# A change to a kernel

A Trainium2 kernel in Tile. Each change is traced through the code before it is run; then its result is given, and at the end why.

## The inputs

From the reference program:

~~~python
D_MODEL = 1024
BATCH = 1
SEQ = 1024
DEPTH = 1
ML_HEADS = 4
ML_HEAD_DIM = 256
ML_W = ML_HEADS * ML_HEAD_DIM
ML_CHUNK = 64
SC_W = D_MODEL
CONV_K = 3
SB_HEADS = 16
SB_HEAD_DIM = 64
SB_W = SB_HEADS * SB_HEAD_DIM
SB_BLOCK = 128
N_BRANCH = 3
D_FF = 4 * D_MODEL
EPS = 1e-6
SPLIT_SIZES = (ML_W, ML_W, ML_W, ML_W, ML_HEADS, ML_HEADS,
               SC_W, SC_W, SC_W,
               SB_W, SB_W, SB_W,
               D_MODEL, D_MODEL, D_MODEL)
N_IN = sum(SPLIT_SIZES)
kernel_name = "hybrid_mlstm_shortconv_stickbreaking_block"
_drawn_inputs = setup_inputs
def setup_inputs(seed: int = 0) -> dict:
    key = jax.random.key(seed)
    ks = jax.random.split(key, 16)
    nrm = jax.random.normal
    x = nrm(ks[0], (BATCH, SEQ, D_MODEL), jnp.float32)
    norm_mix_g = 1.0 + 0.02 * nrm(ks[1], (DEPTH, D_MODEL), jnp.float32)
    w_in = nrm(ks[2], (DEPTH, D_MODEL, N_IN), jnp.float32) * D_MODEL ** -0.5
    b_if = jnp.concatenate([
        0.1 * nrm(ks[3], (DEPTH, ML_HEADS), jnp.float32),
        jnp.linspace(3.0, 6.0, ML_HEADS, dtype=jnp.float32)[None, :]
        + 0.1 * nrm(ks[4], (DEPTH, ML_HEADS), jnp.float32)], axis=-1)
    ml_norm_g = 1.0 + 0.02 * nrm(ks[5], (DEPTH, ML_W), jnp.float32)
    conv_w = nrm(ks[6], (DEPTH, CONV_K, SC_W), jnp.float32) * CONV_K ** -0.5
    w_ml_proj = nrm(ks[7], (DEPTH, ML_W, D_MODEL), jnp.float32) * ML_W ** -0.5
    w_sc_proj = nrm(ks[8], (DEPTH, SC_W, D_MODEL), jnp.float32) * SC_W ** -0.5
    w_sb_proj = nrm(ks[9], (DEPTH, SB_W, D_MODEL), jnp.float32) * SB_W ** -0.5
    w_out = nrm(ks[10], (DEPTH, D_MODEL, D_MODEL), jnp.float32) * D_MODEL ** -0.5
    norm_mlp_g = 1.0 + 0.02 * nrm(ks[11], (DEPTH, D_MODEL), jnp.float32)
    w_up = nrm(ks[12], (DEPTH, D_MODEL, D_FF), jnp.float32) * D_MODEL ** -0.5
    w_down = nrm(ks[13], (DEPTH, D_FF, D_MODEL), jnp.float32) * D_FF ** -0.5
    norm_final_g = 1.0 + 0.02 * nrm(ks[14], (D_MODEL,), jnp.float32)
    return {"x": x, "norm_mix_g": norm_mix_g, "w_in": w_in, "b_if": b_if,
            "ml_norm_g": ml_norm_g, "conv_w": conv_w, "w_ml_proj": w_ml_proj,
            "w_sc_proj": w_sc_proj, "w_sb_proj": w_sb_proj, "w_out": w_out,
            "norm_mlp_g": norm_mlp_g, "w_up": w_up, "w_down": w_down,
            "norm_final_g": norm_final_g}
def setup_inputs(seed=0):
    import zlib
    import numpy as np
    out = dict(_drawn_inputs(seed))
    spreads = {}
    factors = {'ml_norm_g': 6.076, 'norm_mlp_g': 3.568, 'norm_final_g': 2.872}
    for name, (base, spread) in spreads.items():
        noise = np.random.default_rng([zlib.crc32(name.encode()), seed]).standard_normal(out[name].shape)
        drawn = base * np.exp(spread * noise) if base else spread * noise
        out[name] = __import__('jax').numpy.asarray(drawn.astype(out[name].dtype))
    for name, factor in factors.items():
        out[name] = (out[name] * factor).astype(out[name].dtype)
    return out
~~~

## The kernel

This version passes the check below. Parts that the changes do not touch are left out, as marked.

~~~python
from collections import deque
from contextlib import ExitStack
import concourse.bass as bass
import concourse.tile as tile
from concourse import mybir
from concourse.masks import make_identity
from concourse._compat import with_exitstack
F32 = mybir.dt.float32
F32R = mybir.dt.float32r
AF = mybir.ActivationFunctionType
ALU = mybir.AluOpType
PSUM = bass.MemoryType.PSUM
DRAM = bass.MemoryType.DRAM
P = 128
S = 1024
D = 1024
KO = D // P
FF = 4096
EPS = 1e-6
GW = 516
WW = 1056
WP = WW // 2
C_Q, C_K, C_V, C_O = 0, 1024, 2048, 3072
C_SCB, C_SCC, C_SCU = 4104, 5128, 6152
C_SBQ, C_SBK, C_SBV = 7176, 8200, 9224
C_GML, C_GSC, C_GSB = 10248, 11272, 12296
N_R, N_F = 64, 23
N_RAW, N_HI, N_LO, N_SM = 2, 5, 5, 160
GROUPS = ((0, 1), (2, 3), (4, 5, 6, 7))
AHEAD = 2000
NSC = 8
# ... lines 32 to 50 left out
):
    nc = tc.nc
    x, out = x[0], out[0]
    w_in, w_out, w_up, w_down = w_in[0], w_out[0], w_up[0], w_down[0]
    w_ml_proj, w_sc_proj, w_sb_proj = w_ml_proj[0], w_sc_proj[0], w_sb_proj[0]
    cp = ctx.enter_context(tc.tile_pool(name="cp", bufs=1))
    pp = ctx.enter_context(tc.tile_pool(name="pp", bufs=1, space=PSUM))
    dr = ctx.enter_context(tc.tile_pool(name="dr", bufs=1, space=DRAM))
    owner = {}
    class Ring:
        def __init__(self, tiles, tag):
            self.tag, self.tiles = tag, list(tiles)
            self.free = deque(tiles)
            for t in tiles:
                owner[id(t)] = self
        def get(self):
            assert self.free, self.tag
            return self.free.popleft()
        def carve(self, tag, n):
            return Ring([self.get() for _ in range(n)], tag)
        def absorb(self, *rings):
            for r in rings:
                for t in r.tiles:
                    owner[id(t)] = self
                self.free.extend(r.free)
    def free(*ts):
        for t in ts:
            owner[id(t)].free.append(t)
    def ring(pool, tag, n, shape, dt):
        return Ring([pool.tile(shape, dt, tag=f"{tag}{i}", name=f"{tag}{i}") for i in range(n)], tag)
    ring_r = ring(cp, "gr", N_R, [P, GW], F32R)
    ring_f = ring(cp, "gf", N_F, [P, GW], F32)
    ring_wr = ring(cp, "wr", N_RAW, [P, WW], F32)
# ... lines 84 to 87 left out
    def g(name):
        return rings[name].get()
    def plan(base, **counts):
        for n, c in counts.items():
            rings[n] = base.carve(n, c)
    def unplan(base, *names):
        base.absorb(*[rings.pop(n) for n in names])
    smalls = cp.tile([P, N_SM], F32, tag="smalls", name="smalls")
    small_at = [0]
    def small(n=1):
        o = small_at[0] if small_at[0] + n <= N_SM else 0
        small_at[0] = o + n
        return smalls[:, o:o + n]
    def f32(ap):
        return ap.bitcast(F32)
    mm = nc.tensor.matmul
    def mm3(ps, lh, ll, rh, rl, start, stop, chain=False):
        mm(ps, lh, rh, start=start, stop=False, skip_group_check=chain)
        mm(ps, lh, rl, start=False, stop=False, skip_group_check=chain)
        mm(ps, ll, rh, start=False, stop=stop, skip_group_check=chain)
    def split(hi, lo, src, scale=None):
        if scale is None:
            nc.scalar.activation(hi, src, AF.Copy)
            nc.vector.tensor_tensor(lo, src, f32(hi), ALU.subtract)
        else:
            nc.scalar.activation(hi, src, AF.Copy, scale=scale)
            nc.vector.scalar_tensor_tensor(lo, src, scale, f32(hi), ALU.mult, ALU.subtract)
    def load_split(src, k, parts):
        raw = ring_wr.get()
        n = k * src.shape[-1]
        dst = raw[:, :n]
        nc.sync.dma_start(dst if k == 1 else dst.rearrange("p (k c) -> p k c", k=k), src)
        w = n // len(parts)
        for i, (hi, lo) in enumerate(parts):
            split(hi[:, :w], lo[:, :w], raw[:, i * w:(i + 1) * w])
        free(raw)
    def load_w(w, k0, k, c0, n, kp):
        parts = [(ring_wh.get(), ring_wl.get()) for _ in range(k // kp)]
        load_split(w[k0 * P:(k0 + k) * P, c0:c0 + n].rearrange("(k p) c -> p k c", p=P), k, parts)
        return parts
    def dense_ws(w, c0, rhs, evac):
        parts = load_w(w, 0, KO, c0, P, 4)
# ... lines 130 to 138 left out
        for p in parts:
            free(*p)
    def dense_as(c0, n, evac, order=range(8), parts=None):
        parts = parts or load_w(w_in, 0, 4, c0, n, 2) + load_w(w_in, 4, 4, c0, n, 2)
        for tt in order:
# ... lines 144 to 155 left out
    ident = cp.tile([P, P], F32, tag="ident", name="ident")
    make_identity(nc, ident)
    gmix = cp.tile([P, KO], F32, tag="gmix", name="gmix")
    gml = cp.tile([P, KO], F32, tag="gml", name="gml")
    cw = cp.tile([P, 3, KO], F32, tag="cw", name="cw")
    bif = cp.tile([P, 8], F32, tag="bif", name="bif")
    mhalf = cp.tile([P, 4], F32, tag="mhalf", name="mhalf")
    one_c = cp.tile([P, 1], F32, tag="one_c", name="one_c")
    nc.vector.memset(mhalf, -0.5)
    nc.vector.memset(one_c, 1.0)
    def rstd_of(dst, ssq, n, w=1):
        ms = small(4)
        nc.vector.tensor_scalar(ms[:, :w], ssq, 1.0 / n, EPS, ALU.mult, ALU.add)
        nc.gpsimd.tensor_tensor(dst, ms[:, :w], mhalf[:, :w], ALU.pow)
    plan(banks, tp=2)
    hT = [[None, None] for _ in range(KO)]
    xs = [None] * 8
    def load_x(tt):
        xs[tt] = [ring_f.get(), ring_f.get()]
        for c in range(2):
            eng = nc.scalar if c and tt == 0 else nc.sync
            eng.dma_start(xs[tt][c][:, :512], x[tt * P:(tt + 1) * P, c * 512:(c + 1) * 512])
# ... lines 178 to 191 left out
        for tt in grp:
# ... lines 193 to 220 left out
        for tt in grp:
            free(*xs[tt])
    yml_d = [dr.tile([P, S], F32, tag=f"yml{i}", name=f"yml{i}") for i in range(8)]
    ysc_d = [dr.tile([P, S], F32, tag=f"ysc{i}", name=f"ysc{i}") for i in range(8)]
    ysb_d = [dr.tile([P, S], F32, tag=f"ysb{i}", name=f"ysb{i}") for i in range(8)]
    mb_d = [dr.tile([4, 512], F32, tag=f"mb{i}", name=f"mb{i}") for i in range(2)]
    dec_d = dr.tile([4, 4], F32, tag="decd", name="decd")
    colq = cp.tile([P, 8, 4, 4], F32, tag="colq", name="colq")
    decb = cp.tile([P, 4, 4], F32, tag="decb", name="decb")
    gcol = cp.tile([P, 8, 8], F32, tag="gcol", name="gcol")
# ... lines 231 to 278 left out
        def ev_o(tt, ps):
            if tt % 2 == 0:
                st["e"][tt // 2] = g("e")
            e = st["e"][tt // 2][:, (tt % 2) * 256:(tt % 2 + 1) * 256]
            if h == 3:
                nc.vector.tensor_tensor(gcol[:, tt, :], ps[:, 256:264], bif, ALU.add)
            nc.vector.tensor_scalar(e, ps[:, 0:256], -1.0, 87.0, ALU.mult, ALU.min)
            nc.scalar.activation(e, e, AF.Exp)
# ... lines 287 to 289 left out
        def ev_q(j):
            def f(th, ps):
                hi, lo = g("q"), g("q")
                split(hi[:, :512], lo[:, :512], ps)
                st["q"][j][th] = (hi, lo)
            return f
        def ev_k(j):
            def f(th, ps):
                k = g("k32")
                hi, lo = g("k"), g("k")
                nc.scalar.activation(k[:, :512], ps, AF.Copy, scale=0.0625)
                split(hi[:, :512], lo[:, :512], k[:, :512])
                st["k"][j][th] = (hi, lo)
                st["k32"][j][th] = k
            return f
        def ev_v(tt, ps):
            v = g("v")
            split(v[:, 0:256], v[:, 258:514], ps[:, :256])
            nc.gpsimd.memset(f32(v[:, 256:257]), 1.0)
            nc.gpsimd.memset(f32(v[:, 257:258]), 0.0)
            nc.gpsimd.memset(f32(v[:, 514:516]), 0.0)
            st["v"][tt] = v
# ... lines 312 to 436 left out
    def sb_v(j4):
        vt = [None] * 8
        def ev(tt, ps):
            v = g("V")
            v4 = v[:, 0:512].rearrange("p (a b d) -> p a b d", a=2, b=4)
            p4 = ps[:, 0:256].rearrange("p (a b d) -> p a b d", a=2, b=2)
            split(v4[:, :, 0::3, :], v4[:, :, 1:3, :], p4)
            vt[tt] = v
        dense_as(C_SBV + j4 * 256, 256, ev, range(7, -1, -1))
        return vt
    def sb_qk(p):
        Q = [[None, None], [None, None]]
        T = [[None, None] for _ in range(4)]
        def ev_q(th, ps):
            a, b = g("Q"), g("Q")
            A, B = slice(0, 64), slice(64, 128)
            r = slice(0, 512)
            nc.scalar.activation(a[A, r], ps[A, :], AF.Copy)
            nc.scalar.activation(b[B, r], ps[B, :], AF.Copy)
            nc.vector.tensor_tensor(a[B, r], ps[A, :], f32(a[A, r]), ALU.subtract)
            nc.vector.tensor_tensor(b[A, r], ps[B, :], f32(b[B, r]), ALU.subtract)
            Q[0][th], Q[1][th] = a, b
        def ev_k(th, ps):
            t1, t2, t3, t4 = [g("T") for i in range(4)]
            A, B = slice(0, 64), slice(64, 128)
# ... lines 462 to 557 left out
    BANK = (0, 2, 0, 1, 0, 1, 0)
    FIRST = (True, True, False, True, False, False, False)
    ORDER = (0, 3, 2, 1, 4, 5, 6)
    def move(src, dst, n=None):
        ts = [src.free.popleft() for _ in range(len(src.free) if n is None else n)]
        for t in ts:
            owner[id(t)] = dst
        dst.tiles.extend(ts)
        dst.free.extend(ts)
        return ts
    def pool_tt(dst, a, b, op):
        nc.gpsimd.tensor_tensor(dst[:, :512], a[:, :512], b[:, :512], op)
    def left(get, a11, a12, a21, a22):
        s1, s2, s3, s4 = [get() for _ in range(4)]
        pool_tt(s1, a21, a22, ALU.add)
        pool_tt(s2, s1, a11, ALU.subtract)
        pool_tt(s3, a11, a21, ALU.subtract)
        pool_tt(s4, a12, s2, ALU.subtract)
        return (a11, a12, s2, s1, s3, s4, a22), (s1, s2, s3, s4)
    def right(get, b11, b12, b21, b22):
        t1, t2, t3, t4 = [get() for _ in range(4)]
        pool_tt(t1, b12, b11, ALU.subtract)
        pool_tt(t2, b22, t1, ALU.subtract)
        pool_tt(t3, b22, b12, ALU.subtract)
        pool_tt(t4, b21, t2, ALU.subtract)
        return (b11, b21, t2, t1, t3, b22, t4), (t1, t2, t3, t4)
    def blocks_load(w, c0, get):
        a = [[None, None], [None, None]]
        for k in range(2):
            for n in range(2):
                q = get()
                a[n][k] = q
                nc.sync.dma_start(q[:, :512].rearrange("p (k c) -> p k c", k=4),
                                  w[k * 512:(k + 1) * 512, c0 + n * P:c0 + (n + 1) * P]
                                  .rearrange("(k p) c -> p k c", p=P))
        return a
    def w_part(wts, src):
        wh, wl = wts.get(), wts.get()
        split(wh[:, :512], wl[:, :512], src[:, :512])
        return wh, wl
    t_d = [[dr.tile([P, 512], F32, tag=f"td{i}_{k}", name=f"td{i}_{k}") for k in range(4)] for i in range(4)]
    def sums_h(k, ring):
        b11, b12, b21, b22 = [ring.get() for _ in range(4)]
        for t, (hi, lo) in zip((b11, b12, b21, b22), (hT[k][0], hT[k][1], hT[4 + k][0], hT[4 + k][1])):
            pool_tt(t, f32(hi), f32(lo), ALU.add)
        for i, (d, p, q) in enumerate(((b11, b12, b11), (b12, b22, b12), (b22, b22, b11), (b21, b21, b22))):
            pool_tt(d, p, q, ALU.subtract)
            nc.sync.dma_start(t_d[i][k], d[:, :512])
        free(b11, b12, b21, b22)
    def sc_unit(ct):
        cs, zs = [None, None], [None, None]
        def ev_c(th, ps):
            cs[th] = g("sc")
            nc.scalar.activation(cs[th][:, :512], ps, AF.Copy)
        def ev_u(th, ps):
            z = g("sc")
            zs[th] = z
            if th == 0:
                nc.gpsimd.memset(z[:, 0:2], 0.0)
            else:
                nc.gpsimd.tensor_copy(z[:, 0:2], zs[0][:, 512:514])
            nc.vector.tensor_tensor(z[:, 2:514], cs[th][:, :512], ps, ALU.mult)
            t = cs[th]
            nc.vector.tensor_scalar(t[:, :512], z[:, 2:514], cw[:, 2, ct:ct + 1], None, ALU.mult)
            nc.vector.scalar_tensor_tensor(t[:, :512], z[:, 1:513], cw[:, 1, ct:ct + 1], t[:, :512], ALU.mult, ALU.add)
            nc.vector.scalar_tensor_tensor(t[:, :512], z[:, 0:512], cw[:, 0, ct:ct + 1], t[:, :512], ALU.mult, ALU.add)
            if th == 1:
                free(*zs)
        def ev_b(th, ps):
            t = cs[th]
            nc.vector.tensor_tensor(t[:, :512], t[:, :512], ps, ALU.mult)
            nc.sync.dma_start(ysc_d[ct][:, th * 512:(th + 1) * 512], t[:, :512])
            free(t)
        return [(C_SCC + ct * P, ev_c), (C_SCU + ct * P, ev_u), (C_SCB + ct * P, ev_b)]
    def free_all(a):
        for r in a:
            for hl in r:
                free(*hl)
    merged = [[None, None] for _ in range(KO)]
    mhl = [[None, None] for _ in range(KO)]
    sg_d = [[[dr.tile([P, 512], F32, tag=f"sg{b}_{i}_{t}", name=f"sg{b}_{i}_{t}") for t in range(2)] for i in range(KO)]
            for b in range(3)]
    plan(banks, acc=2, z=2, av=2)
    plan(ring_r, q=8, k=8, v=8, ph=4, ks=2, C=2)
    plan(ring_f, e=4, k32=4, nmb=2, C32=1, ft=8, sc=4)
    for h in (3, 0, 1, 2):
        st = ml_proj(h)
        with tc.high_priority(offset=AHEAD):
            ml_attn(h, st)
        sums_h(h, rings["sc"])
    unplan(ring_r, "q", "k", "v", "ph", "ks", "C")
    unplan(ring_f, "e", "k32", "nmb", "C32", "ft")
    plan(ring_r, Q=6, T=10, V=8, ah=8)
    plan(ring_f, u=6, be=10, yo=2, avt=1)
    conv = [u for ct in range(NSC) for u in sc_unit(ct)]
    vt = None
    for p in range(8):
        if p % 2 == 0:
            vt = sb_v(p // 2)
        Q, T = sb_qk(p)
        with tc.high_priority(offset=AHEAD):
            sb_attn(p, Q, T, vt)
        if p % 2 == 1:
            free(*vt[::-1])
        for c0, ev in conv[len(conv) * p // 8:len(conv) * (p + 1) // 8]:
            dense_ws(w_in, c0, hT, ev)
    for ct in range(2):
        def ev_g(th, ps):
            t = g("sc")
            nc.scalar.activation(t[:, :512], ps, AF.Sigmoid)
            nc.sync.dma_start(sg_d[0][ct][th], t[:, :512])
            free(t)
        dense_ws(w_in, C_GML + ct * P, hT, ev_g)
    unplan(ring_r, "Q", "T", "V", "ah")
    unplan(ring_f, "u", "be", "yo", "avt", "sc")
    unplan(banks, "z", "av", "acc", "tp")
    plan(banks, p=8)
    hB = [None] * 7
    hB[0], hB[1], hB[5] = [hT[k][0] for k in range(4)], [hT[4 + k][0] for k in range(4)], [hT[4 + k][1] for k in range(4)]
    for i, d in ((3, 0), (2, 2), (4, 1), (6, 3)):
        hB[i] = []
        for k in range(4):
            hi, lo = ring_r.get(), ring_r.get()
            nc.sync.dma_start(f32(lo[:, :512]), t_d[d][k])
            nc.scalar.activation(hi[:, :512], f32(lo[:, :512]), AF.Copy)
            nc.vector.tensor_tensor(lo[:, :512], f32(lo[:, :512]), f32(hi[:, :512]), ALU.subtract)
            hB[i].append((hi, lo))
    quarters = Ring([t[:, o:o + 512] for t in ring_wr.tiles for o in (0, 528)], "q")
    own_q = move(ring_f, quarters, 4)
    wts = Ring(ring_wh.tiles + ring_wl.tiles, "wts")
    for k in range(4):
        free(*hT[k][1])
    own_w = move(ring_r, wts)
    def unit(c0, off=0, last=None):
        a = blocks_load(w_in, c0, quarters.get)
        parts, made = left(ring_f.get, a[0][0], a[0][1], a[1][0], a[1][1])
        bank = [None] * 3
        s = {}
        o = slice(off, off + 512)
        for i in ORDER:
            wh, wl = w_part(wts, parts[i])
            if FIRST[i]:
                bank[BANK[i]] = g("p")
            ps = bank[BANK[i]]
            for k in range(4):
                ks = slice(k * P, (k + 1) * P)
                rh, rl = hB[i][k]
                mm3(ps, wh[:, ks], wl[:, ks], rh[:, :512], rl[:, :512], FIRST[i] and k == 0, k == 3, True)
            free(wh, wl)
            if i in (0, 2, 3):
                s[i] = ring_f.get()
                nc.scalar.activation(s[i][:, o], ps, AF.Copy)
            elif i == 6:
                s[6] = ring_f.get()
                nc.scalar.activation(s[6][:, o], ps, last or AF.Copy)
                free(ps)
            else:
                j = {1: 0, 4: 3, 5: 2}[i]
                nc.vector.tensor_tensor(s[j][:, o], s[j][:, o], ps, ALU.add)
                if i != 4:
                    free(ps)
        free(*made, *[q for r in a for q in r])
        return [[s[0], s[2]], [s[6], s[3]]]
    def conv_units(ct):
        cs = unit(C_SCC + ct * P, 2)
        us = unit(C_SCU + ct * P)
        for n in range(2):
            for th in range(2):
                z, t = cs[n][th], us[n][th][:, :512]
                if th == 0:
                    nc.gpsimd.memset(z[:, 0:2], 0.0)
                else:
                    nc.gpsimd.tensor_copy(z[:, 0:2], cs[n][0][:, 512:514])
                nc.vector.tensor_tensor(z[:, 2:514], z[:, 2:514], t, ALU.mult)
                nc.vector.tensor_scalar(t, z[:, 2:514], cw[:, 2, ct + n:ct + n + 1], None, ALU.mult)
                nc.vector.scalar_tensor_tensor(t, z[:, 1:513], cw[:, 1, ct + n:ct + n + 1], t, ALU.mult, ALU.add)
                nc.vector.scalar_tensor_tensor(t, z[:, 0:512], cw[:, 0, ct + n:ct + n + 1], t, ALU.mult, ALU.add)
            free(*cs[n])
        bs = unit(C_SCB + ct * P)
        for n in range(2):
            for th in range(2):
                t = bs[n][th][:, :512]
                nc.gpsimd.tensor_tensor(t, t, us[n][th][:, :512], ALU.mult)
                nc.sync.dma_start(ysc_d[ct + n][:, th * 512:(th + 1) * 512], t)
            free(*us[n], *bs[n])
    for ct in range(NSC, KO, 2):
        conv_units(ct)
    for b, c0 in enumerate((C_GML, C_GSC, C_GSB)):
        for ct in range(2 if b == 0 else 0, KO, 2):
            sg = unit(c0 + ct * P, 0, AF.Sigmoid)
            for n, th in ((0, 0), (1, 1), (0, 1), (1, 0)):
                v = sg[n][th][:, :512]
                if (n, th) != (1, 0):
                    nc.scalar.activation(v, v, AF.Sigmoid)
                nc.sync.dma_start(sg_d[b][ct + n][th], v)
            free(*sg[0], *sg[1])
    for i in ORDER:
        for hl in hB[i]:
            free(*hl)
    for t in own_w:
        wts.free.remove(t)
        owner[id(t)] = ring_r
        ring_r.free.append(t)
    for t in own_q:
        quarters.free.remove(t)
        owner[id(t)] = ring_f
        ring_f.free.append(t)
    ring_wh = Ring(ring_wh.tiles, "wh")
    ring_wl = Ring(ring_wl.tiles, "wl")
    unplan(banks, "p")
    plan(banks, acc=6, tp=2)
    def branch(b, w, yd):
        y = []
        for ko in range(KO):
            y.append([(ring_r.get(), ring_r.get()) for _ in range(2)])
            for th in range(2):
                hi, lo = y[ko][th]
                nc.sync.dma_start(f32(lo[:, :512]), yd[ko][:, th * 512:(th + 1) * 512])
                nc.scalar.activation(hi[:, :512], f32(lo[:, :512]), AF.Copy)
                nc.vector.tensor_tensor(lo[:, :512], f32(lo[:, :512]), f32(hi[:, :512]), ALU.subtract)
        for ct in range(KO):
            sg = [ring_f.get() for _ in range(2)]
            for th in range(2):
                nc.sync.dma_start(sg[th][:, :512], sg_d[b][ct][th])
            def ev_p(th, ps):
                s = sg[th][:, :512]
                nc.vector.tensor_tensor(s, s, ps, ALU.mult)
                if b == 0:
                    merged[ct][th] = sg[th]
                    return
                m = merged[ct][th][:, :512]
                nc.vector.tensor_tensor(m, m, s, ALU.add)
                free(sg[th])
            dense_ws(w, ct * P, y, ev_p)
        free_all(y)
    branch(0, w_ml_proj, yml_d)
    branch(1, w_sc_proj, ysc_d)
    branch(2, w_sb_proj, ysb_d)
    def load_rows(w, r0):
        res = [(g("wd"), g("wd")) for _ in range(2)]
        load_split(w[r0:r0 + P, :], 1, res)
        return res
    x1_d = [[dr.tile([P, 512], F32, tag=f"x1{i}_{c}", name=f"x1{i}_{c}") for c in range(2)] for i in range(8)]
    WHOLE = (0, 1, 6)
    gd = [[[dr.tile([P, 2, 2, 256], F32, tag=f"gd{j}_{i}_{h}", name=f"gd{j}_{i}_{h}") for h in range(1 if i in WHOLE else 2)]
           for i in range(7)] for j in range(FF // 512)]
    gmlp = cp.tile([P, KO], F32, tag="gmlp", name="gmlp")
    ssq = gcol[:, :, 0:2]
    rs2 = gcol[:, :, 4]
    nc.sync.dma_start(gmlp, norm_mlp_g[0].rearrange("(k p) -> p k", p=P))
    plan(ring_r, mh=32, wd=32)
    wo = []
    for ko in range(KO):
        for th in range(2):
            hi, lo = g("mh"), g("mh")
            m = merged[ko][th]
            split(hi[:, :512], lo[:, :512], m[:, :512])
            free(m)
            mhl[ko][th] = (hi, lo)
        if ko > 0:
            wo.append(load_rows(w_out, (ko - 1) * P))
    wo.append(load_rows(w_out, D - P))
    quarters = Ring([t[:, o:o + 512] for t in ring_wr.tiles for o in (0, 528)], "q")
    wts = Ring(ring_wh.tiles + ring_wl.tiles, "wts")
    def operand(ring, srcs):
        hl = [(ring.get(), ring.get()) for _ in srcs]
        for (hi, lo), src in zip(hl, srcs):
            split(hi[:, :512], lo[:, :512], src[:, :512])
        return hl
    h2 = [[None] * KO for _ in range(2)]
    hB = [None] * 7
    t1 = [None] * 4
    def sums23(o, eng):
        for k in range(4):
            eng.tensor_tensor(t1[k][:, o], h2[1][4 + k][:, o], t1[k][:, o], ALU.subtract)
        for k in range(4):
            eng.tensor_tensor(h2[1][k][:, o], h2[1][4 + k][:, o], h2[1][k][:, o], ALU.subtract)
    for c in range(2):
        for tt in range(8):
            th, tl = divmod(tt, 4)
            sl = slice(tl * P, (tl + 1) * P)
            if tl == 0:
                for k in range(4):
                    h2[th][c * 4 + k] = ring_f.get()
            xt = ring_f.get()
            nc.sync.dma_start(xt[:, :512], x[tt * P:(tt + 1) * P, c * 512:(c + 1) * 512])
            ps = g("acc")
            for ko in range(KO):
                lh, ll = mhl[ko][th]
                rh, rl = wo[ko][c]
                mm3(ps, lh[:, sl], ll[:, sl], rh[:, :512], rl[:, :512], ko == 0, ko == KO - 1)
            nc.vector.tensor_tensor(xt[:, :512], xt[:, :512], ps, ALU.add)
            nc.scalar.dma_start(x1_d[tt][c], xt[:, :512])
            pt = g("tp")
            for k in range(4):
                nc.tensor.transpose(pt[:, k * P:(k + 1) * P], xt[:, k * P:(k + 1) * P], ident)
            for k in range(4):
                nc.scalar.activation(h2[th][c * 4 + k][:, sl], pt[:, k * P:(k + 1) * P], AF.Copy,
                                     scale=gmlp[:, c * 4 + k:c * 4 + k + 1])
            free(pt)
            nc.scalar.activation(ps, xt[:, :512], AF.Square, accum_out=ssq[:, tt, c:c + 1])
            free(ps, xt)
            if c == 1 and tt == 3:
                for ko in range(KO):
                    free(*mhl[ko][0])
                hB[1] = operand(rings["mh"], h2[0][4:])
            if c == 1 and tt in (5, 6):
                sums23(slice(0, 256) if tt == 5 else slice(256, 384), nc.gpsimd)
            if c == 1 and tl == 0 and th == 0:
                ua = blocks_load(w_up, 0, quarters.get)
                ul = left(ring_f.get, ua[0][0], ua[0][1], ua[1][0], ua[1][1])
                first = [w_part(wts, ul[0][i]) for i in range(5)]
                free(*ua[0], ua[1][0], *ul[1][:3])
        if c == 0:
# ... lines 872 to 874 left out
            for k in range(4):
                t1[k] = ring_f.get()
                pool_tt(t1[k], h2[1][k], h2[0][k], ALU.subtract)
                free(h2[0][k])
            hB[3] = operand(rings["wd"], t1)
    for ko in range(KO):
        free(*wo[ko][1], *mhl[ko][1])
    unplan(ring_r, "mh", "wd")
    def up_operand(i):
        if i == 2:
            sums23(slice(384, 512), nc.vector)
            hB[2] = operand(ring_r, t1)
        elif i == 4:
            hB[4] = operand(ring_r, h2[1][:4])
            free(*h2[1][:4])
        elif i == 5:
            hB[5] = operand(ring_r, h2[1][4:])
            free(*h2[1][4:])
        elif i == 6:
            t4 = h2[0][4:]
            for k in range(4):
                pool_tt(t4[k], t4[k], t1[k], ALU.subtract)
            free(*t1)
            hB[6] = operand(ring_r, t4)
            free(*t4)
    unplan(banks, "acc", "tp")
    plan(banks, p=8)
    def up_tail(u, s):
        parts, made = left(ring_f.get, s[0], s[6], s[2], s[3])
        for i in (0, 1, 6, 3, 2, 4, 5):
            d = [t[:, :, u % 2, :] for t in gd[u // 2][i]]
            v = parts[i][:, :512]
            if i in WHOLE:
                nc.sync.dma_start(d[0], v.rearrange("p (a c) -> p a c", a=2))
                continue
            hi, lo = gts.get(), gts.get()
            split(hi[:, :512], lo[:, :512], v)
            for dd, t in zip(d, (hi, lo)):
                nc.sync.dma_start(dd, f32(t[:, :512]).rearrange("p (a c) -> p a c", a=2))
            free(hi, lo)
        free(*made, *s.values())
    NU = FF // 256
    for u in range(NU):
        if u == 0:
            a, (parts, made) = ua, ul
        else:
            a = blocks_load(w_up, 2 * u * P, quarters.get)
            parts, made = left(ring_f.get, a[0][0], a[0][1], a[1][0], a[1][1])
        bank = [None] * 3
        s = {}
        for i in (0, 3, 1, 2, 4, 5, 6) if u == 0 else ORDER:
            wh, wl = first[i] if u == 0 and i < 5 else w_part(wts, parts[i])
            if hB[i] is None:
                up_operand(i)
            if FIRST[i]:
                bank[BANK[i]] = g("p")
            ps = bank[BANK[i]]
            for k in range(4):
                ks = slice(k * P, (k + 1) * P)
                rh, rl = hB[i][k]
                mm3(ps, wh[:, ks], wl[:, ks], rh[:, :512], rl[:, :512], FIRST[i] and k == 0, k == 3, True)
            free(wh, wl)
            if i in (0, 2, 3):
                s[i] = ring_f.get()
                nc.scalar.activation(s[i][:, :512], ps, AF.Copy)
            elif i == 6:
                s[6] = ring_f.get()
                nc.scalar.activation(s[6][:, :512], ps, AF.Relu)
                free(ps)
            else:
                j = {1: 0, 4: 3, 5: 2}[i]
                nc.vector.tensor_tensor(s[j][:, :512], s[j][:, :512], ps, ALU.add)
                if i != 4:
                    free(ps)
            if i in (1, 4, 5, 6):
                v = s[{1: 0, 4: 3, 5: 2, 6: 6}[i]][:, :512]
                if i != 6:
                    nc.scalar.activation(v, v, AF.Relu)
                nc.scalar.activation(v, v, AF.Square)
        if u == 0:
            free(made[3], a[1][1])
            own_q = move(ring_f, quarters, 6)
            gts = Ring([], "gts")
            move(ring_r, gts, 6)
            move(ring_r, wts)
        else:
            free(*made, *[q for r in a for q in r])
        if u == NU // 2:
            for tt in range(8):
                ss = small()
                nc.vector.tensor_tensor(ss, ssq[:, tt, 0:1], ssq[:, tt, 1:2], ALU.add)
                rs = small()
                rstd_of(rs, ss, D)
                nc.vector.tensor_tensor(rs2[:, tt:tt + 1], rs, rs, ALU.mult)
        if u < NU - 1:
            up_tail(u, s)
    for t in own_q:
        quarters.tiles.remove(t)
        quarters.free.remove(t)
        owner[id(t)] = ring_f
        ring_f.free.append(t)
    for i in ORDER:
        for hl in hB[i]:
            free(*hl)
    move(ring_r, wts)
    x1 = {}
    def finish(tt):
        sq = small(2)
        for c in range(2):
            scr = ring_f.get()
            nc.scalar.activation(scr[:, :512], x1[tt, c][:, :512], AF.Square, accum_out=sq[:, c:c + 1])
            free(scr)
        ss = small()
        nc.vector.tensor_tensor(ss, sq[:, 0:1], sq[:, 1:2], ALU.add)
        rs = small()
        rstd_of(rs, ss, D)
        for c in range(2):
            v = x1[tt, c][:, :512]
            if c == 0 or tt in (6, 7):
                nc.vector.scalar_tensor_tensor(v, v, rs, gf[c][:, :512], ALU.mult, ALU.mult)
            else:
                nc.scalar.activation(v, v, AF.Copy, scale=rs)
                nc.gpsimd.tensor_tensor(v, v, gf[c][:, :512], ALU.mult)
            (nc.scalar if tt == 7 and c else nc.sync).dma_start(out[tt * P:(tt + 1) * P, c * 512:(c + 1) * 512], v)
    NJ = FF // 512
    def down_raw(j, k):
        if j == 0 and k == 1:
            b = [[ring_f.get(), ring_f.get()] for _ in range(2)]
            for r in range(2):
                f0 = (j * 4 + k * 2 + r) * P
                for c in range(2):
                    nc.sync.dma_start(b[r][c][:, :512], w_down[f0:f0 + P, c * 512:(c + 1) * 512])
            return b, [t for r in b for t in r]
        raw = [ring_wr.get(), ring_wr.get()]
        for r in range(2):
            f0 = (j * 4 + k * 2 + r) * P
            nc.sync.dma_start(raw[r][:, :1024], w_down[f0:f0 + P, :])
        return [[raw[r][:, c * 512:(c + 1) * 512] for c in range(2)] for r in range(2)], raw
    def down_left(j, tp, i):
        hi, lo = wts.get(), wts.get()
        src = [t[:, tp].rearrange("p k c -> p (k c)") for t in gd[j][i]]
        if i in WHOLE:
            nc.sync.dma_start(f32(lo[:, :512]), src[0])
            nc.scalar.activation(hi[:, :512], f32(lo[:, :512]), AF.Copy)
            nc.vector.tensor_tensor(lo[:, :512], f32(lo[:, :512]), f32(hi[:, :512]), ALU.subtract)
        else:
            nc.sync.dma_start(f32(hi[:, :512]), src[0])
            nc.sync.dma_start(f32(lo[:, :512]), src[1])
        return hi, lo
    for j in range(NJ):
        wB = [[None, None] for _ in range(7)]
        gl = [None] * 7
        if j == 0:
            blocks, held = [], []
            for k in range(2):
                b, raw = down_raw(j, k)
                parts, made = right(ring_f.get, b[0][0], b[0][1], b[1][0], b[1][1])
                blocks.append(parts)
                held += [*raw, *made]
            for i in ORDER:
                gl[i] = down_left(j, 0, i)
                for k in range(2):
                    wB[i][k] = w_part(wts, blocks[k][i])
            free(*held)
        else:
            for k in range(2):
                b, raw = down_raw(j, k)
                parts, made = right(ring_f.get, b[0][0], b[0][1], b[1][0], b[1][1])
                for i in range(7):
                    wB[i][k] = w_part(wts, parts[i])
                free(*raw, *made)
        if j == NJ - 1:
            gf = [ring_f.get() for _ in range(2)]
            for c in range(2):
                nc.sync.dma_start(gf[c][:, :512], norm_final_g.unsqueeze(0)[:, c * 512:(c + 1) * 512].broadcast_to([P, 512]))
        for tp in range(2):
            if j or tp:
                for i in ORDER:
                    gl[i] = down_left(j, tp, i)
            bank = [[None] * 3 for _ in range(2)]
            for i in ORDER:
                for t in range(2):
                    if FIRST[i]:
                        bank[t][BANK[i]] = g("p")
                    ps = bank[t][BANK[i]]
                    for k in range(2):
                        o = slice(k * 256 + t * P, k * 256 + (t + 1) * P)
                        rh, rl = wB[i][k]
                        mm3(ps, gl[i][0][:, o], gl[i][1][:, o], rh[:, :512], rl[:, :512], FIRST[i] and k == 0, k == 1, True)
                    tl = tp * 2 + t
                    tt, c = ((tl, 0), (tl, 0), (tl, 1), (4 + tl, 1), (4 + tl, 1), (tl, 1), (4 + tl, 0))[i]
                    r2 = rs2[:, tt:tt + 1]
                    if (tt, c) not in x1:
                        x1[tt, c] = ring_f.get()
                        nc.scalar.activation(x1[tt, c][:, :512], ps, AF.Copy, scale=r2)
                    elif i in (0, 3):
                        sn = ring_f.get()
                        acc = x1[tt, c][:, :512]
                        nc.scalar.activation(sn[:, :512], ps, AF.Copy, scale=r2)
                        nc.gpsimd.tensor_tensor(acc, acc, sn[:, :512], ALU.add)
                        free(sn)
                    else:
                        acc = x1[tt, c][:, :512]
                        nc.vector.scalar_tensor_tensor(acc, ps, r2, acc, ALU.mult, ALU.add)
                    if i in (1, 5, 6):
                        free(ps)
                    if 1 <= j <= 4 and i == 2 * (j - 1) % 7:
                        xr = ring_f.get()
                        v = (tl + 4 * (j // 3), j % 2)
                        nc.sync.dma_start(xr[:, :512], x1_d[v[0]][v[1]])
                        acc = x1[v][:, :512]
                        nc.gpsimd.tensor_tensor(acc, acc, xr[:, :512], ALU.add)
                        free(xr)
                    if j == NJ - 1 and i in (5, 6):
                        finish(tl if i == 5 else 4 + tl)
                free(*gl[i])
            if j == 0 and tp == 0:
                up_tail(NU - 1, s)
                move(gts, wts)
        for i in ORDER:
            free(*wB[i][0], *wB[i][1])
_INS = ["x", "norm_mix_g", "w_in", "b_if", "ml_norm_g", "conv_w", "w_ml_proj", "w_sc_proj",
        "w_sb_proj", "w_out", "norm_mlp_g", "w_up", "w_down", "norm_final_g"]
_OUTS = [((1, 1024, 1024), "float32")]
def kernel(**inputs):
    import numpy as _np
    import concourse.bacc as _bacc
    import concourse.tile as _tile
    from concourse import mybir as _mybir
    from concourse.bass_utils import run_bass_kernel_spmd as _run
    nc = _bacc.Bacc("TRN2", target_bir_lowering=False, num_devices=1)
    arrays, args = {}, []
    for name in _INS:
        a = _np.ascontiguousarray(inputs[name])
        arrays[f"in_{name}_dram"] = a
        args.append(nc.dram_tensor(f"in_{name}_dram", a.shape, _mybir.dt.from_np(a.dtype), kind="ExternalInput").ap())
    for i, (shape, dtype) in enumerate(_OUTS):
        dt = _mybir.dt.from_np(_np.dtype(dtype))
        args.append(nc.dram_tensor(f"out_{i}_dram", shape, dt, kind="ExternalOutput").ap())
    with _tile.TileContext(nc, schedule_with_timeline_sim=True) as tc:
        hybrid_block_kernel(tc, *args)
    r = _run(nc, [arrays], core_ids=[0])
    got = tuple(r.results[0][f"out_{i}_dram"] for i in range(len(_OUTS)))
    return got[0]
~~~

## The check

Each version is built for the chip and then run in the instruction-level simulator with its race detector on. The run must end, and the outputs must be finite and agree with the reference within bounds. A version can fail by a data race, a semaphore race, a deadlock, NaN or inf, wrong values, a read of memory that it has not written, or a refusal by the build. The simulator fills memory that was never written with NaN and refuses most reads of bytes that still belong to an earlier tile. Tile gives a tile its slot at its first write; tiles of one tag take their slots in the order in which the code first writes them, while other ready work may be reordered; a deadlock over slots is found when the kernel is built. The race detector takes semaphore waits and drains, with what follows from them, as order. Queue order serves between TensorE's matmuls and transposes, except in the row-tile case below; on another engine it does not order a compute instruction's write after an earlier compute instruction's read, whatever the distance. It also counts as data races, when nothing orders them, two engines on one PSUM bank and 32-partition quadrant, reads included; two matmuls from different row tiles of one tiling mode into one bank and quadrant; and two Pool instructions in which different Q7 cores both read or both write the same 16 partitions, the cores being counted from each operand's start partition. A wait on an engine's compute instruction covers its earlier compute instructions. Most reads of SBUF or PSUM bytes last written under another tensor's name are refused, padding included.

## Change 1, to the kernel above

~~~diff
--- before.py
+++ after.py
@@ -629,6 +629,19 @@
             nc.sync.dma_start(ysc_d[ct][:, th * 512:(th + 1) * 512], t[:, :512])
             free(t)
         return [(C_SCC + ct * P, ev_c), (C_SCU + ct * P, ev_u), (C_SCB + ct * P, ev_b)]
+    NJ = FF // 512
+    wt_d = [[[dr.tile([P, 512], F32, tag=f"wt{i}_{j}_{k}", name=f"wt{i}_{j}_{k}") for k in range(2)] for j in range(NJ)]
+            for i in range(4)]
+    def sums_down(j, k):
+        b11, b12, b21, b22 = [ring_f.get() for _ in range(4)]
+        for r, row in enumerate(((b11, b12), (b21, b22))):
+            f0 = (j * 4 + k * 2 + r) * P
+            for c in range(2):
+                nc.sync.dma_start(row[c][:, :512], w_down[f0:f0 + P, c * 512:(c + 1) * 512])
+        for i, (d, p, q) in enumerate(((b11, b12, b11), (b12, b22, b12), (b22, b22, b11), (b21, b21, b22))):
+            pool_tt(d, p, q, ALU.subtract)
+            nc.sync.dma_start(wt_d[i][j][k], d[:, :512])
+        free(b11, b12, b21, b22)
     def free_all(a):
         for r in a:
             for hl in r:
@@ -742,6 +755,7 @@
             free(*us[n], *bs[n])
     for ct in range(NSC, KO, 2):
         conv_units(ct)
+    todo = [(j, k) for j in range(NJ) for k in range(2)]
     for b, c0 in enumerate((C_GML, C_GSC, C_GSB)):
         for ct in range(2 if b == 0 else 0, KO, 2):
             sg = unit(c0 + ct * P, 0, AF.Sigmoid)
@@ -751,6 +765,9 @@
                     nc.scalar.activation(v, v, AF.Sigmoid)
                 nc.sync.dma_start(sg_d[b][ct + n][th], v)
             free(*sg[0], *sg[1])
+            for _ in range(2 if len(todo) > 6 else 1):
+                if todo:
+                    sums_down(*todo.pop(0))
     for i in ORDER:
         for hl in hB[i]:
             free(*hl)
@@ -798,9 +815,7 @@
         load_split(w[r0:r0 + P, :], 1, res)
         return res
     x1_d = [[dr.tile([P, 512], F32, tag=f"x1{i}_{c}", name=f"x1{i}_{c}") for c in range(2)] for i in range(8)]
-    WHOLE = (0, 1, 6)
-    gd = [[[dr.tile([P, 2, 2, 256], F32, tag=f"gd{j}_{i}_{h}", name=f"gd{j}_{i}_{h}") for h in range(1 if i in WHOLE else 2)]
-           for i in range(7)] for j in range(FF // 512)]
+    gd = [[dr.tile([P, 2, 2, 256], F32, tag=f"gd{j}_{i}", name=f"gd{j}_{i}") for i in range(7)] for j in range(NJ)]
     gmlp = cp.tile([P, KO], F32, tag="gmlp", name="gmlp")
     ssq = gcol[:, :, 0:2]
     rs2 = gcol[:, :, 4]
@@ -902,16 +917,7 @@
     def up_tail(u, s):
         parts, made = left(ring_f.get, s[0], s[6], s[2], s[3])
         for i in (0, 1, 6, 3, 2, 4, 5):
-            d = [t[:, :, u % 2, :] for t in gd[u // 2][i]]
-            v = parts[i][:, :512]
-            if i in WHOLE:
-                nc.sync.dma_start(d[0], v.rearrange("p (a c) -> p a c", a=2))
-                continue
-            hi, lo = gts.get(), gts.get()
-            split(hi[:, :512], lo[:, :512], v)
-            for dd, t in zip(d, (hi, lo)):
-                nc.sync.dma_start(dd, f32(t[:, :512]).rearrange("p (a c) -> p a c", a=2))
-            free(hi, lo)
+            nc.sync.dma_start(gd[u // 2][i][:, :, u % 2, :], parts[i][:, :512].rearrange("p (a c) -> p a c", a=2))
         free(*made, *s.values())
     NU = FF // 256
     for u in range(NU):
@@ -954,8 +960,6 @@
         if u == 0:
             free(made[3], a[1][1])
             own_q = move(ring_f, quarters, 6)
-            gts = Ring([], "gts")
-            move(ring_r, gts, 6)
             move(ring_r, wts)
         else:
             free(*made, *[q for r in a for q in r])
@@ -966,10 +970,8 @@
                 rs = small()
                 rstd_of(rs, ss, D)
                 nc.vector.tensor_tensor(rs2[:, tt:tt + 1], rs, rs, ALU.mult)
-        if u < NU - 1:
-            up_tail(u, s)
-    for t in own_q:
-        quarters.tiles.remove(t)
+        up_tail(u, s)
+    for t in own_q[:4]:
         quarters.free.remove(t)
         owner[id(t)] = ring_f
         ring_f.free.append(t)
@@ -996,103 +998,77 @@
                 nc.scalar.activation(v, v, AF.Copy, scale=rs)
                 nc.gpsimd.tensor_tensor(v, v, gf[c][:, :512], ALU.mult)
             (nc.scalar if tt == 7 and c else nc.sync).dma_start(out[tt * P:(tt + 1) * P, c * 512:(c + 1) * 512], v)
-    NJ = FF // 512
-    def down_raw(j, k):
-        if j == 0 and k == 1:
-            b = [[ring_f.get(), ring_f.get()] for _ in range(2)]
-            for r in range(2):
-                f0 = (j * 4 + k * 2 + r) * P
-                for c in range(2):
-                    nc.sync.dma_start(b[r][c][:, :512], w_down[f0:f0 + P, c * 512:(c + 1) * 512])
-            return b, [t for r in b for t in r]
-        raw = [ring_wr.get(), ring_wr.get()]
-        for r in range(2):
-            f0 = (j * 4 + k * 2 + r) * P
-            nc.sync.dma_start(raw[r][:, :1024], w_down[f0:f0 + P, :])
-        return [[raw[r][:, c * 512:(c + 1) * 512] for c in range(2)] for r in range(2)], raw
+    def down_right(j, k, i):
+        q = quarters.get()
+        if i in (0, 1, 5):
+            f0 = (j * 4 + k * 2 + (i > 0)) * P
+            c = 512 if i == 5 else 0
+            nc.sync.dma_start(q[:, :512], w_down[f0:f0 + P, c:c + 512])
+        else:
+            nc.sync.dma_start(q[:, :512], wt_d[{3: 0, 4: 1, 2: 2, 6: 3}[i]][j][k])
+        hl = w_part(wts, q)
+        free(q)
+        return hl
     def down_left(j, tp, i):
         hi, lo = wts.get(), wts.get()
-        src = [t[:, tp].rearrange("p k c -> p (k c)") for t in gd[j][i]]
-        if i in WHOLE:
-            nc.sync.dma_start(f32(lo[:, :512]), src[0])
-            nc.scalar.activation(hi[:, :512], f32(lo[:, :512]), AF.Copy)
-            nc.vector.tensor_tensor(lo[:, :512], f32(lo[:, :512]), f32(hi[:, :512]), ALU.subtract)
-        else:
-            nc.sync.dma_start(f32(hi[:, :512]), src[0])
-            nc.sync.dma_start(f32(lo[:, :512]), src[1])
+        nc.sync.dma_start(f32(lo[:, :512]), gd[j][i][:, tp].rearrange("p k c -> p (k c)"))
+        nc.scalar.activation(hi[:, :512], f32(lo[:, :512]), AF.Copy)
+        nc.vector.tensor_tensor(lo[:, :512], f32(lo[:, :512]), f32(hi[:, :512]), ALU.subtract)
         return hi, lo
-    for j in range(NJ):
-        wB = [[None, None] for _ in range(7)]
-        gl = [None] * 7
-        if j == 0:
-            blocks, held = [], []
-            for k in range(2):
-                b, raw = down_raw(j, k)
-                parts, made = right(ring_f.get, b[0][0], b[0][1], b[1][0], b[1][1])
-                blocks.append(parts)
-                held += [*raw, *made]
-            for i in ORDER:
-                gl[i] = down_left(j, 0, i)
-                for k in range(2):
-                    wB[i][k] = w_part(wts, blocks[k][i])
-            free(*held)
-        else:
-            for k in range(2):
-                b, raw = down_raw(j, k)
-                parts, made = right(ring_f.get, b[0][0], b[0][1], b[1][0], b[1][1])
-                for i in range(7):
-                    wB[i][k] = w_part(wts, parts[i])
-                free(*raw, *made)
-        if j == NJ - 1:
-            gf = [ring_f.get() for _ in range(2)]
-            for c in range(2):
-                nc.sync.dma_start(gf[c][:, :512], norm_final_g.unsqueeze(0)[:, c * 512:(c + 1) * 512].broadcast_to([P, 512]))
-        for tp in range(2):
-            if j or tp:
-                for i in ORDER:
-                    gl[i] = down_left(j, tp, i)
-            bank = [[None] * 3 for _ in range(2)]
-            for i in ORDER:
-                for t in range(2):
-                    if FIRST[i]:
-                        bank[t][BANK[i]] = g("p")
-                    ps = bank[t][BANK[i]]
-                    for k in range(2):
-                        o = slice(k * 256 + t * P, k * 256 + (t + 1) * P)
-                        rh, rl = wB[i][k]
-                        mm3(ps, gl[i][0][:, o], gl[i][1][:, o], rh[:, :512], rl[:, :512], FIRST[i] and k == 0, k == 1, True)
-                    tl = tp * 2 + t
-                    tt, c = ((tl, 0), (tl, 0), (tl, 1), (4 + tl, 1), (4 + tl, 1), (tl, 1), (4 + tl, 0))[i]
-                    r2 = rs2[:, tt:tt + 1]
+    def down_step(ps, i, j, t, gl, wB):
+        tp, tt = divmod(t, 2)
+        for k in range(2):
+            o = slice(k * 256 + tt * P, k * 256 + (tt + 1) * P)
+            mm3(ps, gl[tp][0][:, o], gl[tp][1][:, o], wB[k][0][:, :512], wB[k][1][:, :512],
+                i in (0, 1, 3) and j == 0 and k == 0, j == NJ - 1 and k == 1, True)
+    def down_take(ps, i, t):
+        tt, c = ((t, 0), (t, 0), (t, 1), (4 + t, 1), (4 + t, 1), (t, 1), (4 + t, 0))[i]
+        acc = x1[tt, c][:, :512]
+        nc.vector.scalar_tensor_tensor(acc, ps, rs2[:, tt:tt + 1], acc, ALU.mult, ALU.add)
+        if i in (1, 5, 6):
+            free(ps)
+        if i in (5, 6):
+            ready.append(tt)
+    gf = [ring_f.get() for _ in range(2)]
+    for c in range(2):
+        nc.sync.dma_start(gf[c][:, :512], norm_final_g.unsqueeze(0)[:, c * 512:(c + 1) * 512].broadcast_to([P, 512]))
+    ready = []
+    bank0 = bank1 = None
+    for i in (0, 1, 2, 3, 5, 4, 6):
+        if i in (0, 1, 3):
+            new = [g("p") for _ in range(4)]
+            if i == 0:
+                bank0 = new
+            else:
+                bank1 = new
+        bank = bank1 if i in (1, 3, 5) else bank0
+        ops = []
+        for j in range(NJ):
+            wB = [down_right(j, k, i) for k in range(2)]
+            gl = [down_left(j, tp, i) for tp in range(2)]
+            if j == 2:
+                for t in range(4):
+                    tt, c = ((t, 0), (t, 0), (t, 1), (4 + t, 1), (4 + t, 1), (t, 1), (4 + t, 0))[i]
                     if (tt, c) not in x1:
                         x1[tt, c] = ring_f.get()
-                        nc.scalar.activation(x1[tt, c][:, :512], ps, AF.Copy, scale=r2)
-                    elif i in (0, 3):
-                        sn = ring_f.get()
-                        acc = x1[tt, c][:, :512]
-                        nc.scalar.activation(sn[:, :512], ps, AF.Copy, scale=r2)
-                        nc.gpsimd.tensor_tensor(acc, acc, sn[:, :512], ALU.add)
-                        free(sn)
-                    else:
-                        acc = x1[tt, c][:, :512]
-                        nc.vector.scalar_tensor_tensor(acc, ps, r2, acc, ALU.mult, ALU.add)
-                    if i in (1, 5, 6):
-                        free(ps)
-                    if 1 <= j <= 4 and i == 2 * (j - 1) % 7:
-                        xr = ring_f.get()
-                        v = (tl + 4 * (j // 3), j % 2)
-                        nc.sync.dma_start(xr[:, :512], x1_d[v[0]][v[1]])
-                        acc = x1[v][:, :512]
-                        nc.gpsimd.tensor_tensor(acc, acc, xr[:, :512], ALU.add)
-                        free(xr)
-                    if j == NJ - 1 and i in (5, 6):
-                        finish(tl if i == 5 else 4 + tl)
-                free(*gl[i])
-            if j == 0 and tp == 0:
-                up_tail(NU - 1, s)
-                move(gts, wts)
-        for i in ORDER:
-            free(*wB[i][0], *wB[i][1])
+                        nc.sync.dma_start(x1[tt, c][:, :512], x1_d[tt][c])
+            if i < 6:
+                for t in range(4):
+                    down_step(bank[t], i, j, t, gl, wB)
+                free(*[a for hl in wB + gl for a in hl])
+            else:
+                ops.append((wB, gl))
+        for t in range(4):
+            if i == 6:
+                for j in range(NJ):
+                    wB, gl = ops[j]
+                    down_step(bank[t], i, j, t, gl, wB)
+            down_take(bank[t], i, t)
+            if i == 6:
+                finish(ready.pop())
+        if i == 5:
+            while ready:
+                finish(ready.pop(0))
 _INS = ["x", "norm_mix_g", "w_in", "b_if", "ml_norm_g", "conv_w", "w_ml_proj", "w_sc_proj",
         "w_sb_proj", "w_out", "norm_mlp_g", "w_up", "w_down", "norm_final_g"]
 _OUTS = [((1, 1024, 1024), "float32")]
~~~

### Trace

1. Hunks in diff order.
 - H1: adds `NJ`, 4×8×2 DRAM tiles `wt_d` of [128,512], and `sums_down(j, k)`: four `ring_f` tiles, four loads from `w_down`, four Pool subtracts, four stores.
 - H2/H3: `todo` list of (j,k), drained in the gate loop.
 - H4: `WHOLE` goes; `gd` becomes one tile per (j,i), tags `gd{j}_{i}`.
 - H5: `up_tail` stores `parts[i]` whole, with no split.
 - H6: `gts` goes, so its 6 `ring_r` tiles go to `wts`.
 - H7: `up_tail` runs for every u; only `own_q[:4]` returns to `ring_f`.
 - H8: `down_raw` and the j-outer loop are replaced by `down_right`, a uniform `down_left`, `down_step`, `down_take`, an i-outer and j-inner loop, and PSUM accumulation over all j in 4+4 banks.

2. Are all 16 `wt_d` pairs written? The gate loop has 3+4+4 = 11 units. `todo` goes 16, 14, 12, 10, 8, 6 over five units (two each while `len(todo) > 6`), then loses one in each of six units, ending at 0. Every (j,k) is produced exactly once, before any read.

3. Does `ring_f` have room in the gate loop? It has 23 tiles, less 4 moved by `own_q = move(ring_f, quarters, 4)`, so 19. A unit takes 4 `made` and 4 `s`; `made` is freed inside and `sg` is freed before `sums_down`, which takes 4 and frees 4. There is room.

4. Are the sums the right ones? By hand: d=b11 becomes b12−b11 = t1 (index 0). d=b12 becomes b22−b12 = t3 (index 1), with b22 still original. d=b22 becomes b22−b11(new) = t2 (index 2). d=b21 becomes b21−b22(new) = t4 (index 3). `right` gives `(b11, b21, t2, t1, t3, b22, t4)`, so i=3→0, 4→1, 2→2, 6→3, exactly the dictionary in `down_right`. The direct cases: i=0 is row 0 column 0; i=1 is row 1 (`(i > 0)`) column 0; i=5 is row 1 column 512. These are b11, b21, b22. The last row block is (28+2+1)·128 = 3968, ending at 4096, in bounds.

5. Are the Pool subtracts legal and ordered? The operands are SBUF F32, all from partition 0, so core k always serves its own 16 partitions. Each store of d and the later read of d are both reads. Ring reuse stays on the same named tiles, where Tile tracks RAW, WAR and WAW. No conflict appears.

6. `gd` layout: a store goes to `gd[u // 2][i][:, :, u % 2, :]`, shape [128,2,256], from 512 columns viewed as (a=2, c=256). A read takes `[:, tp]`, giving [2,256] flattened to 512, with k = u%2. With u from 0 to 15 and i over all seven, all 56 tiles are filled. The last u was formerly stored during j=0; now `up_tail(u, s)` is unconditional and precedes every read.

7. `down_left` splits after loading: the DMA fills `lo` as F32, ScalarE writes the rounded `hi`, and VectorE writes `lo - hi` into `lo`. This is the same value that the former pre-split pair carried. All three touch one tile through views, so the dependencies are tracked.

8. Ring counts at the down phase. `quarters`: 4 halves of the two `ring_wr` tiles plus 6, all free after u=15 (`free(*made, *[q for r in a for q in r])`; at u=0 the blocks were freed earlier and by `free(made[3], a[1][1])`). Four return and 6 stay. `down_right` holds one at a time. `quarters.tiles` keeps stale entries, but nothing rebuilds a ring from it later.
 `ring_f`: 23−6+4 = 21. Uses are `gf` 2, `x1` 16 and `scr` 1, total 19. It fits.

9. Can `wts` run dry at i=6, where `ops` keeps everything? Each j holds 2 pairs `wB` and 2 pairs `gl`, 8 tiles; 8 j give 64. `wts` holds 10 from `ring_wh`+`ring_wl` (`N_HI`, `N_LO`), 8 from `ring_r` at u=0 (64−56 in `hB`), and 56 after `hB` is freed: 74. For i<6 all 8 are freed per j. Part of `hB`'s setup is in left-out lines 872 to 874, but `for hl in hB[i]: free(*hl)` returns whatever it holds. 64 ≤ 74.

10. PSUM banks: 8 `p` tiles, all free after u=15 (`i in (1, 5, 6)` frees three per unit). i=0 takes 4 as bank0; i=1 takes 4 as bank1 and `down_take` frees them; i=3 takes 4 again, and i=5 frees them. i=2, 4 and 6 use bank0, freed at i=6. The supply suffices.

11. Accumulation flags: start is set only for `i in (0, 1, 3) and j == 0 and k == 0`, on the first of three matmuls. A start clears the bits of its whole bank; could it clear a neighbour group? Each t owns its own bank, so no. Later matmuls, i=2 onto i=0's sum included, find bits set and add. The Trainium skill's PSUM page says VectorE accesses leave the bits alone and that hardware permits a synchronised mid-group read, so `down_take` between i=0 and i=2 does no harm on the chip. The VectorE read and the next matmul write of a bank conflict on one tile, so Tile puts a wait between them.

12. Algebra with order 0,1,2,3,5,4,6, Mi being the products summed over j:
 - (t,0): M0 at i=0, M1 at i=1.
 - (t,1): M0+M2 at i=2, M3+M5 at i=5.
 - (4+t,1): M3 at i=3, M0+M2+M4 at i=4.
 - (4+t,0): M0+M2+M4+M6 at i=6.
 These are the four Winograd outputs. Swapping 5 before 4 touches different banks, so neither sum is disturbed.

13. Indexing in `down_step`: t=3 gives tp=1, tt=1, o = k·256+128, equal to the removed loop's slice for tl=3. At i=6 the inner loop rebinds `wB, gl = ops[j]` for j 0..7, so start=False throughout and stop falls at j=7, k=1.

14. Who initialises `x1`? At j=2 of i=0, 2, 3 and 6, `x1_d[tt][c]` is loaded: 4×4 = 16 tiles, each before its first `down_take`, which comes after the j loop (at i=6 too). The residual therefore enters once each; the old copy-initialisation and separate `xr` add are both gone. `x1_d` was fully written in the `wo` phase.

15. `finish` timing: i=5 appends 0..3, and both halves are complete by then ((t,0) after i=1). At i=6 each `ready.pop()` returns 4+t, whose (4+t,1) half closed at i=4. `gf` is loaded before the loop. `rs2` is written at u=8 for all eight tt.

16. Operand legality: `down_take` reads one PSUM tensor, one SBUF tensor and a [P,1] pointer, output in SBUF. Pool touches only SBUF. Names `WHOLE`, `gts` and `down_raw` have no remaining use. The SBUF pools do not grow. DRAM scratch loses 32 `gd` tiles of 512 KiB and gains 64 `wt_d` tiles of 256 KiB, a net of zero.

17. Weighing: no fault was found. The riskiest new element is the 64-tile hold at i=6, closed by `move(ring_r, wts)` after the `hB` frees, giving 74. Next is the long-lived bank0 sum read midway, closed by the start condition and one bank per t. The forecast is that the version passes.

Verdict before the run: it passes the check (chance of passing: 93 in 100).

### Result

The version passed the check. It also gave the right result on a Trainium2 chip.

## Why change 1 passed

A near version produced NaN or inf:

~~~text
NonfiniteError: wt2_7_1_475 has 65536 nan elements, 100%
~~~

From that version to this one:

~~~diff
--- before.py
+++ after.py
@@ -766,5 +766,5 @@
                 nc.sync.dma_start(sg_d[b][ct + n][th], v)
             free(*sg[0], *sg[1])
-            for _ in range(2 if len(todo) > 8 else 1):
+            for _ in range(2 if len(todo) > 6 else 1):
                 if todo:
                     sums_down(*todo.pop(0))
~~~

The easiest place to break is the production schedule of `wt_d`. `sums_down` fills one (j,k) pair per call, and `todo` holds 16 pairs. The gate loop makes only 3+4+4 = 11 units. With `len(todo) > 6`, five units pop two (16, 14, 12, 10, 8 down to 6) and the other six pop one each, so the list ends at 0. Nothing after the loop drains it.

With `len(todo) > 8`, four units pop two, leaving 8, and seven pop one. That makes 15 calls and leaves (7,1) unproduced. The near version's message fits exactly: `wt2_7_1` is `wt_d[2][7][1]`, and its 65536 elements are the whole [128, 512] tile, all NaN.

The index 2 also fits. The down phase goes i = 0, 1, 2; the first two read `w_down` directly, and i=2 is the first to load from `wt_d`, through `{3: 0, 4: 1, 2: 2, 6: 3}`.

The deciding rule is a count in the code, plus the stated fact of the check that memory never written holds NaN. All four sums of a pair come from one call, so a complete list completes every later read.

The trace in hindsight. The forecast was right. Step 2 decided it: it counted 11 units, ran `todo` down to 0 and concluded that every pair is written before any read, which is exactly what the near version breaks. Recounted: 4·8·2 = 64 `wt_d` tiles, 10+8+56 = 74 `wts` tiles against 64 held, 23−6+4 = 21 `ring_f` tiles against 19 used, 8 banks. Step 17 ranked the 64-tile hold as riskiest, though the `todo` count had the thinner margin, with no call to spare. Step 9 rested partly on left-out lines for `hB`; the pass settles that doubt, as it does the mid-accumulation PSUM reads of step 11.

To carry over. When a change spreads the producing of scratch data over the trips of an unrelated loop, count the trips and the items popped in each, and check that the list reaches zero before the first consumer.
